# A change to a kernel

A Trainium2 kernel in raw Bass. Each change is traced through the code before it is run; then its result is given, and at the end why.

## The inputs

From the reference program:

~~~python
D_MODEL = 2048
BATCH = 1
SEQ = 256
DEPTH = 1
DEC_BATCH = 8
DEC_SEQ = 1
PAST_LEN = 1024
PAGE_SIZE = 128
M_HEADS = 4
M_DK = 256
M_DV = 256
M_CHUNK = 64
A_HEADS = 16
A_KV_HEADS = 4
A_HEAD_DIM = 64
A_GROUP = A_HEADS // A_KV_HEADS
WINDOW = 128
A_BLOCK = WINDOW
M_QK_W = M_HEADS * M_DK
M_V_W = M_HEADS * M_DV
A_Q_W = A_HEADS * A_HEAD_DIM
A_KV_W = A_KV_HEADS * A_HEAD_DIM
SPLIT_SIZES = (M_QK_W, M_QK_W, M_V_W, M_V_W, M_HEADS, M_HEADS, A_Q_W, A_KV_W, A_KV_W)
IN_COLS = 2 * M_QK_W + 2 * M_V_W + 2 * M_HEADS + A_Q_W + 2 * A_KV_W
MIX_WIDTH = M_V_W + A_Q_W
N_GROUPS = 4
EXPERTS_PER_GROUP = 8
N_EXPERTS = N_GROUPS * EXPERTS_PER_GROUP
TOP_K = 2
D_EXPERT = 512
MOE_BLOCK = 128
PLE_DIM = 256
EPS = 1e-6
kernel_name = 'hymba_mlstm_swa_hmoe_step'
_drawn_inputs = setup_inputs
def setup_inputs(seed: int = 0) -> dict:
    key = jax.random.key(seed)
    ks = jax.random.split(key, 32)
    f32 = jnp.float32
    def nrm(k, shape, scale):
        return jax.random.normal(k, shape, f32) * scale
    D = D_MODEL
    return {
        'x_prompt': nrm(ks[0], (BATCH, SEQ, D), 1.0),
        'x_sample': nrm(ks[1], (DEC_BATCH, DEC_SEQ, D), 1.0),
        'p_prompt': nrm(ks[2], (DEPTH, BATCH, SEQ, PLE_DIM), 1.0),
        'p_sample': nrm(ks[3], (DEPTH, DEC_BATCH, DEC_SEQ, PLE_DIM), 1.0),
        'state_mlstm_C': nrm(ks[4], (DEPTH, DEC_BATCH, M_HEADS, M_DV, M_DK), 0.1),
        'state_mlstm_n': nrm(ks[5], (DEPTH, DEC_BATCH, M_HEADS, M_DK), 0.5),
        'state_mlstm_m': nrm(ks[6], (DEPTH, DEC_BATCH, M_HEADS), 1.0),
        'state_swa_k': nrm(ks[7], (DEPTH, DEC_BATCH, WINDOW, A_KV_HEADS, A_HEAD_DIM), 1.0),
        'state_swa_v': nrm(ks[8], (DEPTH, DEC_BATCH, WINDOW, A_KV_HEADS, A_HEAD_DIM), 1.0),
        'g_mix': 1.0 + nrm(ks[9], (DEPTH, D), 0.05),
        'w_in': nrm(ks[10], (DEPTH, D, IN_COLS), D ** -0.5),
        'b_igate': nrm(ks[11], (DEPTH, M_HEADS), 0.1),
        'b_fgate': 3.0 + 3.0 * jax.random.uniform(ks[12], (DEPTH, M_HEADS), f32),
        'g_mh': 1.0 + nrm(ks[13], (DEPTH, M_V_W), 0.05),
        'attn_sinks': nrm(ks[14], (DEPTH, A_HEADS), 0.5),
        'w_out': nrm(ks[15], (DEPTH, MIX_WIDTH, D), MIX_WIDTH ** -0.5),
        'g_ffn': 1.0 + nrm(ks[16], (DEPTH, D), 0.05),
        'w_router_g': nrm(ks[17], (DEPTH, D, N_GROUPS), D ** -0.5),
        'b_router_g': nrm(ks[18], (DEPTH, N_GROUPS), 0.01),
        'w_router_e': nrm(ks[19], (DEPTH, D, N_EXPERTS), D ** -0.5),
        'b_router_e': nrm(ks[20], (DEPTH, N_EXPERTS), 0.01),
        'w_gate': nrm(ks[21], (DEPTH, N_EXPERTS, D, D_EXPERT), D ** -0.5),
        'w_up': nrm(ks[22], (DEPTH, N_EXPERTS, D, D_EXPERT), D ** -0.5),
        'w_down': nrm(ks[23], (DEPTH, N_EXPERTS, D_EXPERT, D), D_EXPERT ** -0.5),
        'g_ple': 1.0 + nrm(ks[24], (DEPTH, D), 0.05),
        'w_ple_gate': nrm(ks[25], (DEPTH, D, D), D ** -0.5),
        'w_ple_proj': nrm(ks[26], (DEPTH, PLE_DIM, D), PLE_DIM ** -0.5),
        'g_final': 1.0 + nrm(ks[27], (D,), 0.05),
    }
def setup_inputs(seed=0):
    import zlib
    import numpy as np
    out = dict(_drawn_inputs(seed))
    spreads = {}
    factors = {'attn_sinks': 4.213, 'b_router_g': 3.329, 'b_router_e': 3.255, 'g_ple': 6.6}
    for name, (base, spread) in spreads.items():
        noise = np.random.default_rng([zlib.crc32(name.encode()), seed]).standard_normal(out[name].shape)
        drawn = base * np.exp(spread * noise) if base else spread * noise
        out[name] = __import__('jax').numpy.asarray(drawn.astype(out[name].dtype))
    for name, factor in factors.items():
        out[name] = (out[name] * factor).astype(out[name].dtype)
    return out
~~~

## The kernel

This version passes the check below. Parts that the changes do not touch are left out, as marked.

~~~python
from collections import namedtuple
from contextlib import ExitStack
import numpy as np
import concourse.bass as bass
from concourse import mybir
F32 = mybir.dt.float32
F32R = mybir.dt.float32r
I32 = mybir.dt.int32
ALU = mybir.AluOpType
ACT = mybir.ActivationFunctionType
AX = mybir.AxisListType.X
P = 128
D = 2048
KD = D // P
SEQ, NS = 256, 8
NT = SEQ + NS
TILES = ((0, P), (P, P), (SEQ, NS))
MH, DK = 4, 256
AH, KV, HD = 16, 4, 64
WIN = 128
NG, NE, EPG = 4, 32, 8
# ... lines 22 to 27 left out
GW = 512
CK = 4
NCH = KD // CK
SLOTS = 32
# ... lines 32 to 36 left out
EI = 2
# ... lines 38 to 66 left out
    def link(ins):
        engine.wait_ge(counted.sem, counted.inc(ins))
# ... lines 69 to 72 left out
        self.ps = ctx.enter_context(nc.psum_tensor("ps", [P, 8, 512], F32))
        self.act_chain = Counted(self.sem("act_chain"))
        self.dve_chain = Counted(self.sem("dve_chain"))
# ... lines 76 to 90 left out
        used, _, last = core.chunks[q - NCH]
# ... lines 92 to 101 left out
    nc, ps = core.nc, core.ps
    g, c, last = core.chunks[q]
# ... lines 104 to 124 left out
def act_banks(core, act, g, dst, func=ACT.Copy):
# ... lines 126 to 133 left out
            core.nc.vector.tensor_copy(dst(j), core.ps[:, j, 0:NT]).then_inc(core.copied["V"], 1)
def mix_project(core, w, hT, mixT, pT, m, ctx):
    nc, ps = core.nc, core.ps
    S = lambda name, shape, dt=F32: core.sb(name, shape, dt, ctx)
# ... lines 138 to 160 left out
    core.first_spent = range(min(x.num for x in q.values()), max(x.num for x in q.values()) + 1)
    first, after = 0, core.first_chunk[A_GROUPS]
    with nc.Block() as block:
        @block.gpsimd
        def _(pool):
# ... lines 166 to 171 left out
            pool.sem_inc(q["n_consts"], 1)
            link(nc.gpsimd.memset(wg8[:], 0.0))
            link(nc.gpsimd.memset(core.ones[:], 1.0))
            pool.sem_inc(q["n_ones"], 1)
# ... lines 176 to 178 left out
            pool.sem_inc(q["n_zero"], 1)
# ... lines 180 to 184 left out
            pool.sem_inc(q["n_gate_fold"], 1)
# ... lines 186 to 190 left out
            pool.sem_inc(q["m_causal"], 1)
# ... lines 192 to 302 left out
        def _(dve):
# ... lines 304 to 335 left out
                V.tensor_tensor(pT[:, GROUP_TILES[0] + j, :], ps[:, j, 0:NT], r_wide[:], ALU.mult).then_inc(core.copied["V"], 1)
# ... lines 337 to 356 left out
            V.tensor_scalar(arow[:, 2, :], arow[:, 2, :], DK ** -0.5, None, ALU.mult).then_inc(q["m_arow"], 1)
# ... lines 358 to 373 left out
            dve.sem_inc(q["m_diag"], 1)
# ... lines 375 to 384 left out
def attention(core, w, out, hT, pT, mixT, ctx):
    nc, ps = core.nc, core.ps
    S = lambda name, shape, dt=F32: core.sb(name, shape, dt, ctx)
# ... lines 388 to 401 left out
    first, after = core.first_chunk[A_GROUPS], core.first_chunk[A_GROUPS + X_GROUPS]
# ... lines 403 to 408 left out
    core.spent = range(min(x.num for x in q.values()), max(x.num for x in q.values()) + 1)
    def span(b):
        return 128 * (b + 1)
    with nc.Block() as block:
        @block.gpsimd
        def _(pool):
# ... lines 415 to 423 left out
            pool.sem_inc(q["a_const"], 1)
        @block.sync
        def _(sp):
            sp.dma_start(sinks[:], w["attn_sinks"].to_broadcast([P, AH])).then_inc(q["a_sinks"], 16)
            for i, name in enumerate(("state_swa_k", "state_swa_v")):
                rows = w[name][0].rearrange("b s h d -> s b (h d)")
                for a, b in ((0, 112), (112, 127)):
                    sp.dma_start(kv[a:b, i, :, :], rows[a + 1:b + 1]).then_inc(q["a_win"], 16)
# ... lines 432 to 535 left out
        def _(act):
# ... lines 537 to 539 left out
            def turned(u):
# ... lines 541 to 546 left out
                nc.scalar.activation(dst, src, ACT.Copy).then_inc(q["a_turned"], 1)
# ... lines 548 to 568 left out
            for i in range(2):
                nc.scalar.activation(kT[:, i::2, P - 1], pT[:, AK0 + i, SEQ:NT], ACT.Copy).then_inc(q["s_kcopy"], 1)
# ... lines 571 to 574 left out
            nc.scalar.activation(spT, ps[:, 6:8, :].rearrange("p a (b c) -> p (a b) c", c=P), ACT.Copy).then_inc(q["s_pT"], 1)
# ... lines 576 to 585 left out
        def _(dve):
# ... lines 587 to 639 left out
            twice = lambda x: x.rearrange("p b (o d) -> p b o d", o=1).to_broadcast([P, NS, 2, HD])
# ... lines 641 to 645 left out
def load_state(core, sp, w, cst, b):
    src = w["state_mlstm_C"][0, b].rearrange("h (v p) k -> p (h v) k", p=P)
    sp.dma_start(cst[:, b % C_SLOTS, :].rearrange("p (t k) -> p t k", k=DK), src).then_inc(core.state_landed[b % C_SLOTS], 16)
def mlstm(core, w, out, hT, pT, mixT, m, ctx):
    nc, ps = core.nc, core.ps
    S = lambda name, shape, dt=F32: core.sb(name, shape, dt, ctx)
# ... lines 652 to 654 left out
    skq = spare[0:NS, 0:2 * MH * DK].rearrange("p (i c) -> p i c", i=2)
    vaug = S("vaug", [P, 2, MH, DK + 1])
    kq = S("kq", [P, 2, 2, MH * DK])
    n0 = S("n0", [NS, MH, DK])
# ... lines 659 to 662 left out
    prods = S("prods", [P, 2, DK])
    junk = S("junk", [P, DK])
    et, cols, col, sg, tab, mend, cst = m["et"], m["cols"], m["col"], m["sg"], m["tab"], m["mend"], m["cst"]
    names = ("m_ones m_nstate m_rowsT m_rows m_st m_wt m_num m_den m_root m_hh m_hT m_mix "
             "m_diag2 m_tab2T m_rows_out m_kq0 m_kq1 m_cdec m_cnew m_num2 m_sqs m_ssum "
             "m_stored m_cstored m_nrec m_nq").split()
    q = {n: core.sem(n, ctx) for n in names}
    core.last_spent = range(min(x.num for x in q.values()), max(x.num for x in q.values()) + 1)
    first_group = A_GROUPS + X_GROUPS
    first, after = core.first_chunk[first_group], core.first_chunk[first_group + 2 + O_GROUPS]
# ... lines 673 to 675 left out
    with nc.Block() as block:
        @block.gpsimd
        def _(pool):
            link = chain(pool, core.pool_chain)
            pool.sem_clear(core.spent)
            link(nc.gpsimd.memset(vaug[:, :, :, DK:DK + 1], 1.0))
            pool.sem_inc(q["m_ones"], 1)
            wide = lambda i: sg[:, i, :].rearrange("p (h o) -> p h o", o=1).to_broadcast([NS, MH, DK])
# ... lines 684 to 686 left out
            link(nc.gpsimd.tensor_tensor(n0[:], n0[:], wide(6), ALU.mult))
            pool.wait_ge(q["m_rows_out"], 16)
            link(nc.gpsimd.tensor_tensor(kk, kk, wide(7), ALU.mult))
            link(nc.gpsimd.tensor_tensor(kk, kk, n0[:], ALU.add))
            pool.sem_inc(q["m_nrec"], 1)
            nc.gpsimd.tensor_tensor(n0[:], kk, qq, ALU.mult).then_inc(q["m_nq"], 1)
        @block.sync
        def _(sp):
            def spread(b):
                src = core.kq_rows[b:b + 1, :].to_broadcast([P, 2 * MH * DK])
# ... lines 697 to 707 left out
            for b in range(NS):
                sp.wait_ge(q["m_cnew"], 8 * (b + 1))
                dst = out["sample_C"][0, b].rearrange("h (v p) k -> p (h v) k", p=P)
                sp.dma_start(dst, cst[:, b % C_SLOTS, :].rearrange("p (t k) -> p t k", k=DK)).then_inc(q["m_cstored"], 16)
# ... lines 712 to 732 left out
        def _(pe):
            def turn(n):
                tile, off, t = jobs[n]
                t0, rows = TILES[t]
                if n >= 4:
                    pe.wait_ge(q["m_rows"], n - 3)
                for i in range(4):
                    last = nc.tensor.transpose(ps[0:rows, 4 + n % 4, i * P:(i + 1) * P],
                                               pT[:, tile + off + i, t0:t0 + rows], core.ident[:])
# ... lines 742 to 753 left out
            def values(h):
# ... lines 755 to 757 left out
                for t in range(2):
                    for s in range(t + 1):
                        lhs = et[:, h, t * P:(t + 1) * P] if s == 0 else et[:, h, 256:384]
                        last = nc.tensor.matmul(ps[:, 6 + t, 0:DK + 1], lhs, vaug[:, s, h, :],
# ... lines 762 to 793 left out
            nc.tensor.matmul(ps[:, 5, 480:512], core.ones[0:NS, :], diag[:].rearrange("p b h -> p (b h)"),
# ... lines 795 to 811 left out
            for v in range(2):
                last = nc.tensor.matmul(ps[:, 4, 480:512], core.ones[:], v4[:, v], start=(v == 0), stop=(v == 1))
# ... lines 814 to 816 left out
        def _(act):
            link = chain(act, core.act_chain)
            def copy_rows(n):
                tile, off, t = jobs[n]
                act.wait_ge(q["m_rowsT"], n + 1)
                rows = TILES[t][1]
                src = ps[0:rows, 4 + n % 4, :]
# ... lines 824 to 827 left out
                else:
                    dst = vaug[:, t, off // 2:off // 2 + 2, 0:DK]
                    src = src.rearrange("p (h c) -> p h c", h=2)
                nc.scalar.activation(dst, src, ACT.Copy).then_inc(q["m_rows"], 1)
            def decay(b):
                act.wait_ge(core.state_landed[b % C_SLOTS], 16 * (b // C_SLOTS + 1))
                for h in range(MH):
                    c = cst[:, b % C_SLOTS, h * 512:(h + 1) * 512]
                    nc.scalar.activation(c, c, ACT.Copy, scale=tab[:, 0, b, h:h + 1]).then_inc(q["m_cdec"], 1)
# ... lines 837 to 853 left out
            for b in range(2):
                for h in range(MH):
                    link(nc.scalar.activation(junk[:], hh[:, b, h, :], ACT.Square, accum_out=col[:, 3, b * MH + h:b * MH + h + 1]))
            nc.scalar.activation(col[:, 4, :], col[:, 3, :], ACT.Sqrt, scale=1.0 / DK, bias=core.eps[:]).then_inc(q["m_root"], 1)
# ... lines 858 to 865 left out
            nc.scalar.activation(vd[:, 0:4, :], ps[:, 4, 480:512].rearrange("p (h b) -> p h b", h=MH), ACT.Sqrt,
                                 scale=1.0 / DK, bias=core.eps[:]).then_inc(q["m_root"], 1)
            partial(3)
        @block.vector
        def _(dve):
# ... lines 871 to 873 left out
            def weigh(h):
                dve.wait_ge(q["m_st"], h + 1)
                V.scalar_tensor_tensor(et[:, h], ps[:, 4 + h % 2, 0:384], DK ** -0.5, et[:, h],
                                       ALU.mult, ALU.mult).then_inc(q["m_wt"], 1)
            def divide(h):
                dve.wait_ge(q["m_num"], h + 1)
                for b in range(2):
                    i = b * MH + h
                    den, rec = col[:, 1, i:i + 1], col[:, 2, i:i + 1]
                    link(V.tensor_copy(rec, ps[:, 6 + b, DK:DK + 1]))
# ... lines 884 to 886 left out
                    V.tensor_scalar(hh[:, b, h, :], ps[:, 6 + b, 0:DK], rec, None, ALU.mult).then_inc(q["m_den"], 1)
            def weighted_values():
                dve.wait_ge(q["m_hT"], 8)
                V.tensor_copy(core.end_cols[:], cols[:, 2])
                for h in range(MH):
                    for b in range(2):
                        V.tensor_scalar(hh[:, b, h, :], vaug[:, b, h, 0:DK], cols[:, 2, b, h:h + 1], None, ALU.mult)
            def sample_state(b):
                dve.wait_ge(q[f"m_kq{b % 2}"], 16 * (b // 2 + 1))
                for t in range(8):
                    h = t // 2
                    c = cst[:, b % C_SLOTS, t * DK:(t + 1) * DK]
                    if t % 2 == 0:
                        dve.wait_ge(q["m_cdec"], b * MH + h + 1)
                    V.scalar_tensor_tensor(c, kq[:, b % 2, 0, h * DK:(h + 1) * DK], vd[:, t, b:b + 1], c,
                                           ALU.mult, ALU.add).then_inc(q["m_cnew"], 1)
            def sample_values(b):
                for t in range(8):
# ... lines 905 to 909 left out
                    V.tensor_tensor_reduce(prods[:, n % 2, :], cst[:, b % C_SLOTS, t * DK:(t + 1) * DK],
                                           kq[:, b % 2, 1, h * DK:(h + 1) * DK], 1.0, 0.0,
# ... lines 912 to 930 left out
            link(V.tensor_reduce(sg[:, 9, :], n0[:], AX, ALU.add))
# ... lines 932 to 934 left out
            eye = core.ident[0:NS, 0:NS].rearrange("p (b o) -> p b o", o=1).to_broadcast([NS, NS, MH])
            V.tensor_tensor(diag[:], eye, sg[:, 9, :].rearrange("p (o h) -> p o h", o=1).to_broadcast([NS, NS, MH]),
# ... lines 937 to 954 left out
            dve.sem_inc(q["m_hh"], 1)
# ... lines 956 to 975 left out
            link(V.tensor_tensor(num[:], num[:], core.gcols[:, 16:24].rearrange("p (j o) -> p j o", o=1).to_broadcast([P, 8, NS]),
# ... lines 977 to 979 left out
def dispatch_sems(core):
    names = ("chunk_used rank_moved hot_ready pick_step picked x_gathered flag_ready "
             "gathered x_turned x_copied x_back x_back_made gain_landed gu_copied gate_folded up_folded sig_ready "
             "h_step h_ready y_copied_act y_copied_dve sel_step sel_ready sum_made sum_taken pe_tick dve_tick extra_landed0 extra_landed1 early_landed pp_ready pp_copied passes_done slow_added late_ready late_turned late_rows first_steps").split()
    return {n: core.sem(n) for n in names}
def one_hot(core, dve, rt, shared, rank):
    return core.nc.vector.tensor_tensor(rt["hot"][:], rt["slot"][:].rearrange("p (o s) -> p o s", o=1).to_broadcast([P, 6, SLOTS]),
                                 rank.rearrange("p (m o) -> p m o", o=1).to_broadcast([P, 6, SLOTS]), ALU.is_equal)
def pick_slots(core, dve, rt, shared, ix, column):
    V = core.nc.vector
    V.tensor_tensor(rt["both"][:], rt["hot"][:], rt["pick_r"][:, :, column].to_broadcast([P, 6, SLOTS]), ALU.mult
                    ).then_inc(shared["pick_step"], 1)
    dve.wait_ge(shared["pick_step"], ix + 1)
    V.tensor_tensor(rt["mine"][:], rt["both"][:, 0:3, :], rt["both"][:, 3:6, :], ALU.add).then_inc(shared["picked"], 1)
def gather_slots(core, pe, rt, shared, ix):
    nc, ps = core.nc, core.ps
    pe.wait_ge(shared["picked"], ix + 1)
    pe.sem_inc(shared["pe_tick"], 1)
    for t, (_, n) in enumerate(TILES):
        for a in range(4):
            last = nc.tensor.matmul(ps[a * SLOTS:(a + 1) * SLOTS, 2, :], rt["mine"][0:n, t, :],
                                    core.x_res[0:n, t, a * GW:(a + 1) * GW], start=(t == 0), stop=(t == 2))
    last.then_inc(shared["x_gathered"], 1)
def slots_copy(core, act, rt, shared, ix):
    act.wait_ge(shared["x_gathered"], ix + 1)
    core.nc.scalar.activation(rt["xe"][:], core.ps[:, 2, :], ACT.Copy).then_inc(shared["gathered"], 1)
def x_copy(core, dve, rt, shared, ix):
    dve.wait_ge(shared["x_turned"], ix + 2)
    gain = rt["gain"][:].rearrange("p i (k o) -> p k i o", o=1).to_broadcast([P, EK, EI, SLOTS])
# ... lines 1009 to 1011 left out
def choose_rows(core, dve, rt, shared, j, first):
    V, acc = core.nc.vector, core.acc
    V.tensor_tensor(acc["both"].rearrange("p m (q s) -> p m q s", q=4),
                    rt["hot"][:].rearrange("p m (o s) -> p m o s", o=1).to_broadcast([P, 6, 4, SLOTS]),
                    rt["pick_w"][:, :, first].rearrange("p m (q o) -> p m q o", o=1).to_broadcast([P, 6, 4, SLOTS]), ALU.mult
                    ).then_inc(shared["sel_step"], 1)
    dve.wait_ge(shared["sel_step"], j + 1)
    V.tensor_tensor(acc["mine"], acc["both"][:, 0:3, :], acc["both"][:, 3:6, :], ALU.add).then_inc(shared["sel_ready"], 1)
def rows_turn(core, pe, shared, j):
    nc, ps, mine = core.nc, core.ps, core.acc["mine"]
# ... lines 1022 to 1024 left out
    for t, (t0, n) in enumerate(TILES):
        last = nc.tensor.transpose(ps[:, 5, t0:t0 + n], mine[0:n, t, :], core.ident[0:n, 0:n])
# ... lines 1027 to 1031 left out
    nc, ps, acc = core.nc, core.ps, core.acc
# ... lines 1033 to 1039 left out
    V, ps, acc = core.nc.vector, core.ps, core.acc
# ... lines 1041 to 1046 left out
    nc, ps = core.nc, core.ps
# ... lines 1048 to 1053 left out
def x_take_back(core, act, shared):
    for f in range(KD):
        act.wait_ge(shared["x_back_made"], f + 1)
        core.nc.scalar.activation(core.acc["x"][:, f, :], core.ps[:, (5, 6, 7)[f % 3], 0:NT], ACT.Copy).then_inc(shared["x_back"], 1)
def late_rows_turn(core, pe, shared, i):
    nc, ps, mine = core.nc, core.ps, core.acc["mine"]
# ... lines 1060 to 1063 left out
    for t, (t0, n) in enumerate(TILES):
        last = nc.tensor.transpose(ps[:, 5, t0:t0 + n], mine[0:n, t, :], core.ident[0:n, 0:n])
# ... lines 1066 to 1071 left out
def y_copy(core, engine, copy, a, q, copied):
    copy(core.acc["y"][q * SLOTS:(q + 1) * SLOTS, a * GW:(a + 1) * GW], core.ps[a * SLOTS:(a + 1) * SLOTS, 4, :]
# ... lines 1074 to 1081 left out
    nc, ps = core.nc, core.ps
# ... lines 1083 to 1089 left out
def ple_copy(core, act, shared, g):
    for f in range(4 * g, 4 * g + 4):
        act.wait_ge(shared["pp_ready"], f + 1)
        core.nc.scalar.activation(ple_place(core, f), core.ps[:, (5, 6, 7)[f % 3], 0:NT], ACT.Copy).then_inc(shared["pp_copied"], 1)
def route(core, w, out, part, mixT, space, rt, shared, ctx):
    nc, ps = core.nc, core.ps
    S = lambda name, shape, dt=F32: core.sb(name, shape, dt, ctx)
# ... lines 1097 to 1101 left out
    br = S("br", [P, NL])
    both_halves = S("logit_fold", [P, NL])
    lg = S("lg", [P, 3, NL])
    a, b4 = S("ra", [P, 3, NG]), S("rb", [P, 3, NG])
    el, pick = S("el", [P, 3, NE]), S("pick", [P, 2, 3, NE])
    both, before = S("both", [P, 4, NE]), S("before", [P, 3, NE])
    taken = rt["hot"][:].rearrange("p m s -> p (m s)")[:, 0:6 * NE].rearrange("p (m e) -> p m e", m=6)
    c = S("rc", [P, 10, 3])
    down4, down32 = S("down4", [P, NG]), S("down32", [P, NE])
    valid = S("valid", [P, 1])
    ss, r = S("ffn_ss", [P, 3, 4]), S("ffn_r", [P, 3])
    junk, exp_first = S("ffn_junk", [P, GW]), S("exp_first", [P, 1])
# ... lines 1114 to 1120 stand in the diff
    vw = core.raw[:, NCH, :].rearrange("p (b h k) -> p b h k", b=2, h=MH)
    ktok = core.raw[:, NCH + 1, :].rearrange("p (b c) -> p b c", b=2)
    flat = part[:].rearrange("p k t -> p (k t)")
    cout = [tail["pps"][:]] + [flat[:, c:c + 2 * DK] for c in (2560, 3072, 3584)]
    state_bank = (3, 7, 1, 4)
    def pool(pool):
        link = chain(pool, core.pool_chain)
        G = nc.gpsimd
        pool.sem_clear(core.last_spent)
        pool.wait_ge(q["r_xT"], 16)
        for k in range(8):
            G.tensor_tensor(part[:, k, :], part[:, k, :], oT[:, k, :], ALU.add).then_inc(q["r_added"], 1)
        pool.wait_ge(q["r_wr_landed"], 16)
        link(G.tensor_tensor(wr, wr, core.gcols[:, 24:40].rearrange("p (k o) -> p k o", o=1).to_broadcast([P, KD, WIDE]),
                             ALU.mult))
        pool.sem_inc(q["r_wr"], 1)
        for k in range(8, KD):
            G.tensor_tensor(part[:, k, :], part[:, k, :], oT[:, k, :], ALU.add).then_inc(q["r_added"], 1)
        link(G.memset(both[:, 3, :], 0.0))
# ... lines 1140 to 1142 left out
        link(G.affine_select(out=valid[:], in_=valid[:], compare_op=ALU.is_gt, fill=0.0, base=NS, pattern=[[0, 1]],
                             channel_multiplier=-1))
        link(G.memset(lg[:, 2, :], 0.0))
        link(G.iota(rt["slot"][:], pattern=[[1, SLOTS]], base=0, channel_multiplier=0, allow_small_or_imprecise_dtypes=True))
        link(G.iota(rt["level"][:], pattern=[[SLOTS, PASSES]], base=0, channel_multiplier=0, allow_small_or_imprecise_dtypes=True))
        link(G.memset(both_halves[:], 0.0))
        for h in range(2):
            own = slice(h * WIDE, h * WIDE + 32)
            link(G.tensor_copy(both_halves[own, 0:32], core.ident[own, own]))
            own = slice(h * WIDE + 32, h * WIDE + 64)
            link(G.tensor_copy(both_halves[own, 32:NL], core.ident[own, own][:, 0:NL - 32]))
        link(G.memset(rt["pick_r"][:, :, NE:NE + 1], 0.0))
        for b in range(4):
            own = slice(b * SLOTS, (b + 1) * SLOTS)
            link(G.tensor_copy(rt["fold"][own, :], core.ident[own, own]))
        pool.sem_inc(q["r_const"], 1)
    def sync(sp):
# ... lines 1160 to 1171 left out
        sp.dma_start(br[:, 0:NG], w["b_router_g"].to_broadcast([P, NG])).then_inc(q["r_br"], 16)
        sp.dma_start(br[:, NG:NL], w["b_router_e"].to_broadcast([P, NE])).then_inc(q["r_br"], 16)
# ... lines 1174 to 1191 left out
        sp.wait_ge(q["r_state"], MH)
        sp.wait_ge(q["r_nT"], 1)
        item(EXTRA, 1)
    def tensor(pe):
# ... lines 1196 to 1205 left out
        def logits(g, tiles=range(4)):
            if g == 0:
                pe.wait_ge(q["r_wr"], 1)
            for k in (4 * g + i for i in tiles):
                own = slice(k % 2 * WIDE, (k % 2 + 1) * WIDE)
# ... lines 1211 to 1213 left out
        def state(h, b):
            for v in range(2):
                last = nc.tensor.matmul(ps[:, state_bank[h], v * DK:(v + 1) * DK], vw[:, b, h, v * P:(v + 1) * P],
                                        ktok[:, b, h * DK:(h + 1) * DK], start=(b == 0 and v == 0),
                                        stop=(b == 1), skip_group_check=True)
            if b == 1:
                last.then_inc(q["r_state"], 1)
        def normaliser():
            for b in range(2):
                for h in range(MH):
                    last = nc.tensor.matmul(ps[32 * h:32 * h + 1, 3, 0:DK], core.end_cols[:, b, h:h + 1],
                                            ktok[:, b, h * DK:(h + 1) * DK], start=(b == 0), stop=(b == 1))
            last.then_inc(q["r_nT"], 1)
        pe.sem_inc(shared["chunk_used"], ECH)
        pe.sem_inc(shared["x_turned"], 1)
# ... lines 1229 to 1233 left out
            project_chunk(core, pe, mixT, first + 2 * g + 1)
        for tiles in (range(3), range(3, 4)):
            turn(3, tiles)
            logits(3, tiles)
        state(0, 0)
        pe.wait_ge(q["r_const"], 1)
        pe.wait_ge(q["r_l_copied"], 1)
        for t, (t0, n) in enumerate(TILES):
            last = nc.tensor.matmul(ps[0:n, 0, t * NL:(t + 1) * NL], lT[:, t0:t0 + n], both_halves[:], start=True, stop=True)
        last.then_inc(q["r_folded"], 1)
        state(0, 1)
        state(1, 0)
# ... lines 1246 to 1263 stand in the diff
        for g in range(4):
            own = slice(g * GW, (g + 1) * GW)
            for t in (0, 2):
                n = TILES[t][1]
                act.wait_ge(q["r_turned"], 3 * g + t + 1)
                link(nc.scalar.activation(junk[0:n, :], ps[0:n, 4 + t, :], ACT.Square, accum_out=ss[0:n, t, g:g + 1]))
            if g == 3:
                act.sem_inc(q["r_squared"], 1)
                act.wait_ge(q["r_mean"], 1)
                nc.scalar.activation(r[:], r[:], ACT.Sqrt).then_inc(q["r_root"], 1)
# ... lines 1274 to 1294 stand in the diff
    def vector(dve):
        link = chain(dve, core.dve_chain)
        V = nc.vector
        wide = lambda row, n: row.rearrange("p (t o) -> p t o", o=1).to_broadcast([P, 3, n])
        over = lambda row, n: row.rearrange("p (o e) -> p o e", o=1).to_broadcast([P, 3, n])
        V.memset(ss[:], 1.0).then_inc(q["r_ss"], 1)
        def square(g):
            dve.wait_ge(q["r_turned"], 3 * g + 2)
            rows1 = core.x_res[:, 1, g * GW:(g + 1) * GW]
            V.tensor_copy(rows1, ps[:, 5, :]).then_inc(q["r_taken1"], 1)
            dve.wait_ge(q["r_taken1"], g + 1)
            link(V.tensor_tensor_reduce(rt["xe"][:], rows1, rows1, 1.0, 0.0, ALU.mult, ALU.add, ss[:, 1, g:g + 1]))
        for g in range(4):
# ... lines 1308 to 1312 left out
                V.tensor_tensor(oT[:, 4 * g + j, :], ps[:, j, 0:NT], part[:, 4 * g + j, :], ALU.add).then_inc(core.copied["V"], 1)
# ... lines 1314 to 1317 left out
        link(V.tensor_reduce(r[:], ss[:], AX, ALU.add))
# ... lines 1319 to 1326 left out
        gl, le = lg[:, :, 0:NG], lg[:, :, NG:NL]
        def first_max(src, n, top, onehot, tmp, down):
            link(V.tensor_reduce(top, src, AX, ALU.max))
            link(V.tensor_tensor(tmp, src, wide(top, n), ALU.is_equal))
            link(V.tensor_tensor(tmp, tmp, over(down[:], n), ALU.mult))
            link(V.tensor_reduce(c[:, 9, :], tmp, AX, ALU.max))
            link(V.tensor_tensor(onehot, tmp, wide(c[:, 9, :], n), ALU.is_equal))
        first_max(gl, NG, c[:, 0, :], b4[:], a[:], down4)
        link(V.tensor_scalar(b4[:], b4[:], 1.0, BIG, ALU.subtract, ALU.mult))
        link(V.tensor_tensor(el[:].rearrange("p t (g e) -> p t g e", g=NG), le.rearrange("p t (g e) -> p t g e", g=NG),
                             b4[:].rearrange("p t (g o) -> p t g o", o=1).to_broadcast([P, 3, NG, EPG]), ALU.add))
        first_max(el[:], NE, c[:, 3, :], pick[:, 0], both[:, 0:3, :], down32)
        link(V.scalar_tensor_tensor(el[:], pick[:, 0], -2.0 * BIG, el[:], ALU.mult, ALU.add))
# ... lines 1340 to 1360 stand in the diff
        x_copy(core, dve, rt, shared, 0)
        dve.wait_ge(q["r_exp1"], 1)
        link(V.tensor_reduce(c[:, 1, :], a[:], AX, ALU.add))
        link(V.reciprocal(c[:, 2, :], c[:, 1, :]))
        dve.wait_ge(q["r_exp2"], 1)
        link(V.tensor_scalar(c[:, 6, :], c[:, 5, :], 1.0, None, ALU.add))
        link(V.reciprocal(c[:, 7, :], c[:, 6, :]))
        link(V.tensor_tensor(rt["wt"][:, 0, :], c[:, 7, :], c[:, 2, :], ALU.mult))
        link(V.tensor_tensor(rt["wt"][:, 1, :], rt["wt"][:, 0, :], c[:, 5, :], ALU.mult))
        link(V.tensor_tensor(rt["pick_w"][:].rearrange("p (i t) e -> p i t e", i=2), pick[:],
                             rt["wt"][:].rearrange("p i (t o) -> p i t o", o=1).to_broadcast([P, 2, 3, NE]), ALU.mult))
    return {"pool": pool, "sync": sync, "tensor": tensor, "scalar": scalar, "vector": vector, "extra": extra, "wp_landed": q["r_wp"], "state_stored": (q["r_cstored"], 32 * MH),
            "pin_landed": (q["r_pin"], 16), "free": oT}
def expert_chunk(core, w, m, i, e, at):
    rows = w[("w_gate", "w_up", "w_down")[m]][0]
    rows = rows.rearrange("e (i p k) c -> e i p (k c)", i=EI, p=P)
    return rows[bass.ds(e, 1), i, :, :].rearrange("o p c -> (o p) c"), ring_slot(core, at)
# ... lines 1378 to 1381 left out
def experts(core, w, rt, routing, finish, q, ctx):
    nc, ps = core.nc, core.ps
    S = lambda name, shape, dt=F32: core.sb(name, shape, dt, ctx)
    xe, xT, gu, fold = rt["xe"], rt["xT"], rt["gu"], rt["fold"]
    sig, hid = S("sig", [P, 4, SLOTS]), S("hid", [P, 4, SLOTS])
# ... lines 1387 to 1393 left out
    def passes(engine, first, body, between, after=None):
# ... lines 1395 to 1405 left out
    with nc.Block() as block:
        @block.sync
        def _(sp):
# ... lines 1409 to 1439 left out
            def all_landed():
                sp.wait_ge(q["first_steps"], 32)
                for i in range(EI):
                    sp.wait_ge(landed[2 * EI + i], 16 * FULL)
                    sp.sem_inc(landed[2 * EI + i], 16 * LATE)
# ... lines 1445 to 1451 left out
        def _(act):
            def expert(p, e, n, q4):
                act.wait_ge(q["chunk_used"], n * ECH + ECH + EI)
                nc.scalar.activation(gu[:, 0, :], ps[:, GATE, :], ACT.Copy).then_inc(q["gu_copied"], 1)
                act.wait_ge(q["gate_folded"], n + 1)
                nc.scalar.activation(sig[:], ps[:, GB, 0:4 * SLOTS].rearrange("p (k s) -> p k s", k=4), ACT.Sigmoid
                                     ).then_inc(q["sig_ready"], 1)
                act.wait_ge(q["chunk_used"], n * ECH + ECH + 2 * EI)
                nc.scalar.activation(gu[:, 1, :], ps[:, UP, :], ACT.Copy).then_inc(q["gu_copied"], 1)
                slots_copy(core, act, rt, q, p * (NE + 1) + e + 1)
                act.wait_ge(q["chunk_used"], n * ECH + 2 * ECH)
                copy = lambda dst, src: nc.scalar.activation(dst, src, ACT.Copy)
# ... lines 1464 to 1474 left out
            def late(i):
                for q4 in range(4):
# ... lines 1477 to 1479 left out
                    nc.scalar.activation(gu[:, 0, :], ps[:, GATE, :], ACT.Copy).then_inc(q["gu_copied"], 1)
                    act.wait_ge(q["gate_folded"], e + 1)
                    nc.scalar.activation(sig[:], ps[:, GB, 0:4 * SLOTS].rearrange("p (k s) -> p k s", k=4), ACT.Sigmoid
# ... lines 1483 to 1485 left out
                    nc.scalar.activation(gu[:, 1, :], ps[:, UP, :], ACT.Copy).then_inc(q["gu_copied"], 1)
            def first():
                act.sem_inc(q["y_copied_act"], 2)
# ... lines 1489 to 1497 left out
            def as_if_down():
                act.sem_inc(q["y_copied_act"], 2 * LATE)
# ... lines 1500 to 1505 left out
        def _(dve):
            V = nc.vector
            def hidden(n, dst, ready):
                dve.wait_ge(q["up_folded"], n + 1)
                dve.wait_ge(q["sig_ready"], n + 1)
                V.tensor_tensor(hid[:], ps[:, GB, 0:4 * SLOTS].rearrange("p (k s) -> p k s", k=4), sig[:], ALU.mult
                                ).then_inc(q["h_step"], 1)
                dve.wait_ge(q["h_step"], n + 1)
                V.tensor_tensor(dst, ps[:, GB, 4 * SLOTS:8 * SLOTS].rearrange("p (k s) -> p k s", k=4), hid[:], ALU.mult
                                ).then_inc(ready, 1)
            def four(p, i):
                j = p * groups + i
                for q4 in range(4):
                    e = i * 4 + q4
                    n = p * NE + e
                    pick_slots(core, dve, rt, q, p * (NE + 1) + e + 1, bass.ds(e + 1, 1))
# ... lines 1522 to 1532 left out
            def late(i):
                for q4 in range(4):
                    e = i * 4 + q4
                    pick_slots(core, dve, rt, q, e + 1, bass.ds(e + 1, 1))
# ... lines 1537 to 1542 left out
            def first():
                dve.sem_inc(q["sum_taken"], SUMS)
                dve.sem_inc(q["late_ready"], 1)
                dve.sem_inc(q["late_rows"], 1)
# ... lines 1547 to 1550 left out
            def body(p):
# ... lines 1552 to 1556 left out
                pick_slots(core, dve, rt, q, p * (NE + 1), slice(0, 1))
# ... lines 1558 to 1561 left out
                dve.sem_inc(q["dve_tick"], 1)
            def as_if_down():
                dve.sem_inc(q["h_ready"], LATE)
                dve.sem_inc(q["y_copied_dve"], 2 * LATE)
                dve.sem_inc(q["sum_taken"], LATE // 4 * SUMS)
            def all_added():
                dve.sem_inc(q["slow_added"], 1)
# ... lines 1569 to 1572 left out
        def _(pe):
            def x_turn(ix):
                pe.wait_ge(q["gathered"], ix + 1)
                pe.sem_inc(q["pe_tick"], 1)
# ... lines 1577 to 1583 left out
            def project(m, i, n):
# ... lines 1585 to 1593 left out
                for k in range(EK):
                    own = slice(k % 4 * SLOTS, (k % 4 + 1) * SLOTS)
# ... lines 1596 to 1603 left out
                    last = nc.tensor.matmul(ps[own, (GATE, UP)[m], :], xT[:, k, i * SLOTS:(i + 1) * SLOTS],
# ... lines 1605 to 1607 left out
            def folded(m, n, whole=True):
                pe.wait_ge(q["gu_copied"], 2 * n + (m + 1))
                for j in range(4):
                    if whole:
                        rows = gu[:, m, :].rearrange("p (i r k) -> p i k r", i=EI, k=2)[:, j // 2, j % 2]
                    else:
                        rows = gu[:, m, j * P:(j + 1) * P]
                    last = nc.tensor.matmul(ps[:, GB, (m * 4 + j) * SLOTS:(m * 4 + j + 1) * SLOTS], rows, fold[:], start=True, stop=True)
                last.then_inc(q[("gate_folded", "up_folded")[m]], 1)
            def down(n):
                pe.wait_ge(q["h_ready"], n + 1)
                pe.wait_ge(q["y_copied_act"], n * 2 + 2)
                for i in range(EI):
                    pe.wait_ge(landed[2 * EI + i], n * 16 + 16)
                    for k in range(2):
                        for a in range(4):
                            last = nc.tensor.matmul(ps[a * SLOTS:(a + 1) * SLOTS, YB, :], hid[:, 2 * i + k, :],
# ... lines 1625 to 1627 left out
            def four(p, i, ple=False, back=False):
                j = p * groups + i
                for q4 in range(4):
# ... lines 1631 to 1639 left out
                    gather_slots(core, pe, rt, q, p * (NE + 1) + e + 1)
# ... lines 1641 to 1654 left out
            def late(i):
                for q4 in range(4):
# ... lines 1657 to 1663 left out
                    gather_slots(core, pe, rt, q, e + 1)
# ... lines 1665 to 1678 left out
            def body(p):
                pe.wait_ge(q["x_copied"], p * (NE + 1))
                gather_slots(core, pe, rt, q, p * (NE + 1))
# ... lines 1682 to 1688 left out
            def as_if_down():
                late_done()
                pe.sem_inc(q["chunk_used"], 2 * LATE)
                pe.sem_inc(q["sum_made"], LATE // 4 * SUMS)
            def passes_done():
                pe.wait_ge(q["slow_added"], 1)
                pe.sem_inc(q["passes_done"], 1)
# ... lines 1696 to 1710 left out
def finish_stage(core, w, shared, out_y):
    nc, ps, acc = core.nc, core.ps, core.acc
    x, late_h, late_rowsT, scaled = acc["x"], acc["late_h"], acc["late_rowsT"], acc["scaled"]
    rows = core.x_res[:].rearrange("p t c -> p (t c)")
    pre = rows[:, 0:KD * NT].rearrange("p (n t) -> p n t", t=NT)
    gate = [rows[:, (KD + 2 * i) * NT:(KD + 2 * i + 2) * NT].rearrange("p (n t) -> p n t", t=NT) for i in range(3)]
# ... lines 1717 to 1721 left out
    junk = spare[:, 7 * NT:7 * NT + 1]
    NC = D // CW
    GROUPS, PAIRS, LAST = LATE // 4, KD // 2, NC - 1
    names = ("down_done y_taken sums_done block_ready x_added x_scaled squared totalled gate_done gate_taken "
             "logit_ready gate_ready x_updated y_squared y_weighted t_scaled t_total t_root t_ready t_done t_stored").split()
# ... lines 1727 to 1743 left out
    def wide(row):
        return row.rearrange("p (o t) -> p o t", o=1).to_broadcast([P, 2, NT])
# ... lines 1746 to 1773 left out
    def tensor(pe):
        def down(c, j):
# ... lines 1776 to 1782 left out
            for k in range(4):
                for i in range(4):
                    l = 4 * j + i
                    last = nc.tensor.matmul(ps[i * SLOTS:(i + 1) * SLOTS, Y_BANKS[n % 2], 0:CW], late_h[:, 4 * l + k, :],
# ... lines 1787 to 1815 left out
        def most_total():
            pe.wait_ge(q["totalled"], LAST)
            for f in range(CK2):
                nc.tensor.matmul(ps[:, FIRST_TOTAL, 0:NT], core.ones[:], total[:, f, :], start=(f == 0), stop=False)
        def first_total():
            pe.wait_ge(q["squared"], NC)
            for f in range(CK2):
                last = nc.tensor.matmul(ps[:, FIRST_TOTAL, 0:NT], core.ones[:], squares[LAST % 2][:, f, :], start=False, stop=(f == CK2 - 1))
            last.then_inc(q["t_total"], 1)
        def last_total(i):
            pe.wait_ge(q["y_squared"], i + 1)
            for f in range(2):
                last = nc.tensor.matmul(ps[:, LAST_TOTAL, 0:NT], core.ones[:], squares[i % 2][:, f, :],
# ... lines 1829 to 1863 left out
    def scalar(act):
        def bounced(c, j):
            n = c * GROUPS + j
            act.wait_ge(q["down_done"], n + 1)
            if n >= 2:
                before = n - 2
                if before % GROUPS == GROUPS - 1:
                    act.wait_ge(q["block_ready"], CK2 * (before // GROUPS + 1))
                else:
                    act.wait_ge(q["sums_done"], before // GROUPS * (GROUPS - 1) + before % GROUPS + 1)
            nc.scalar.activation(bounce[n % 2], ps[:, Y_BANKS[n % 2], 0:CW], ACT.Copy).then_inc(q["y_taken"], 1)
# ... lines 1875 to 1893 left out
        def weigh(i):
            for f in (2 * i, 2 * i + 1):
                nc.scalar.activation(pre[:, f, :], x[:, f, :], ACT.Copy, scale=core.gcols[:, 56 + f:57 + f]).then_inc(q["y_weighted"], 1)
# ... lines 1897 to 1925 left out
    def vector(dve):
        link = chain(dve, core.dve_chain)
        V = nc.vector
# ... lines 1929 to 1940 left out
        def taken(c, n):
# ... lines 1942 to 1956 left out
        def rooted_logits(i):
            own = pre[:, 2 * i:2 * i + 2, :]
            dve.wait_ge(q["logit_ready"], i + 1)
            V.tensor_tensor(own, own, wide(root), ALU.mult).then_inc(q["t_scaled"], 1)
# ... lines 1961 to 1983 left out
        for i in range(PAIRS):
            own = slice(2 * i, 2 * i + 2)
            dve.wait_ge(q["y_weighted"], 2 * i + 2)
            V.tensor_tensor(x[:, own, :], pre[:, own, :], wide(root), ALU.mult).then_inc(q["t_done"], 1)
# ... lines 1988 to 1996 left out
def build(nc, w, out):
    with ExitStack() as ctx:
        core = Core(nc, ctx, projection_groups())
        core.laid_chunks = w["mix_chunks"]
        core.raw = core.sb("raw", [P, RAW, 2048])
        core.x_res = core.sb("x_res", [P, 3, D])
        core.gain_row = core.sb("gain_row", [P, D])
        core.state_landed = [core.sem(f"state_landed{i}") for i in range(C_SLOTS)]
        core.amax_rows = nc.dram_tensor("amax_rows", (MH, SEQ), F32, kind="Internal").ap()
        core.kq_rows = nc.dram_tensor("kq_rows", (NS, 2 * MH * DK), F32, kind="Internal").ap()
        core.ident, core.ones = core.sb("ident", [P, P]), core.sb("ones", [P, P])
        core.upper, core.gcols = core.sb("upper", [P, P]), core.sb("gcols", [P, 72])
        core.eps, core.early = core.sb("eps", [P, 1]), core.sb("early", [P, EK * GW])
        core.end_cols = core.sb("end_cols", [P, 2, MH])
        core.more = core.sb("more", [P, RAW, 2048])
# ... lines 2012 to 2014 left out
        with ExitStack() as mix:
            S = lambda name, shape: core.sb(name, shape, F32, mix)
# ... lines 2017 to 2026 left out
        core.gate_landed = 16 * (len(core.chunks) // NCH) + 16
        core.expert_landed = [core.sem(f"expert_landed{i}") for i in range(ECH)]
        rt = {"slot": core.sb("slot", [P, SLOTS]), "level": core.sb("level", [P, PASSES]), "wt": core.sb("wt_tok", [P, 2, 3]),
              "rank": core.sb("rank", [P, 6]), "pick_w": core.sb("pick_w", [P, 6, NE]), "hot": core.sb("hot", [P, 6, SLOTS]),
              "both": core.sb("both_slots", [P, 6, SLOTS]), "mine": core.sb("mine", [P, 3, SLOTS]),
              "pick_r": core.sb("pick_r", [P, 6, NE + 1]), "flag": core.sb("flag", [1, PASSES], I32),
              "fold": core.sb("fold", [P, SLOTS]), "gain": core.sb("ffn_gain", [P, EI, EK]), "xe": core.sb("xe", [P, GW])}
        space = core.sb("space", [P, 2080])
        core.wp = [pair[:, 0:D], space[:, 0:D]]
# ... lines 2036 to 2040 left out
        core.pinT = core.sb("pinT", [P, 2, NT])
        core.tail = {"pps": core.sb("pps", [P, GW])}
# ... lines 2043 to 2061 left out
def kernel(**inputs):
# ... lines 2063 to 2077 left out
    for group in projection_groups():
        rows = np.asarray(inputs[group.weights])[0, group.k0 * P:group.k1 * P, group.col:group.col + GW]
# ... lines 2080 to 2087 left out
    laid.update((name, inputs[name]) for name in _INS)
# ... lines 2089 to 2100 left out
~~~

## The check

Each version is built for the chip and then run in the instruction-level simulator with its race detector on. The run must end, and the outputs must be finite and agree with the reference within bounds. A version can fail by a data race, a semaphore race, a deadlock, NaN or inf, wrong values, a read of memory that it has not written, or a refusal by the build. The simulator fills memory that was never written with NaN and refuses most reads of bytes that still belong to an earlier tile.

## Change 1, to the kernel above

~~~diff
--- before.py
+++ after.py
@@ -1114,7 +1114,7 @@
     extra = [[oT[:].rearrange("p k t -> p (k t)")[:, 0:4096]], [core.gain_row[:], mixT[:].rearrange("p k t -> p (k t)")[:, D + 64:2 * D + 64]]]
     names = ("r_xT r_added r_ss r_wr_landed r_wr r_br r_pin r_wp r_const r_squared r_turned r_taken r_taken1 r_logits "
              "r_l_copied r_folded r_mean r_root r_in1 r_in2 r_exp1 r_exp2 "
-             "r_rank r_before r_ranked r_state r_c r_nT r_n r_cstored").split()
+             "r_rank r_before r_counted r_ranked r_state r_c r_nT r_n r_cstored").split()
     q = {n: core.sem(n) for n in names}
     first_group = A_GROUPS + X_GROUPS + 2 + O_GROUPS
     first = core.first_chunk[first_group]
@@ -1246,18 +1246,22 @@
         state(1, 1)
         state(2, 0)
         state(2, 1)
+        pe.wait_ge(q["r_c"], 1)
+        normaliser()
         pe.wait_ge(q["r_rank"], 1)
-        nc.tensor.matmul(ps[:, 0, P:2 * P], core.upper[:], both[:].rearrange("p t e -> p (t e)"), start=True, stop=False)
-        pe.wait_ge(q["r_before"], 1)
-        nc.tensor.matmul(ps[:, 0, P + NE:2 * P], core.ones[:], before[:].rearrange("p t e -> p (t e)"), start=False, stop=True
-                         ).then_inc(q["r_ranked"], 1)
+        rows = both[:, 0:3, :].rearrange("p t e -> p (t e)")
+        nc.tensor.matmul(ps[:, 0, P:P + 3 * NE], core.upper[:], rows, start=True, stop=False)
+        for t in range(2):
+            for u in range(t + 1, 3):
+                last = nc.tensor.matmul(ps[:, 0, P + u * NE:P + (u + 1) * NE], core.ones[:], both[:, t, :], start=False, stop=(t == 1))
+        last.then_inc(q["r_ranked"], 1)
         pe.wait_ge(q["r_taken"], 8)
         pe.wait_ge(q["r_taken1"], 4)
         state(3, 0)
+        gather_slots(core, pe, rt, shared, 0)
         state(3, 1)
-        gather_slots(core, pe, rt, shared, 0)
-        pe.wait_ge(q["r_c"], 1)
-        normaliser()
+        pe.wait_ge(q["r_before"], 1)
+        nc.tensor.matmul(ps[:, 0, 2 * P:2 * P + NE], core.ones[:], before[:, 2, :], start=True, stop=True).then_inc(q["r_counted"], 1)
     def scalar(act):
         link = chain(act, core.act_chain)
         act.wait_ge(q["r_ss"], 1)
@@ -1274,21 +1278,23 @@
             for t in (0, 2):
                 n = TILES[t][1]
                 nc.scalar.activation(core.x_res[0:n, t, own], ps[0:n, 4 + t, :], ACT.Copy).then_inc(q["r_taken"], 1)
-        for h in range(MH):
+        def state_out(h):
             act.wait_ge(q["r_state"], h + 1)
             nc.scalar.activation(cout[h], ps[:, state_bank[h], :], ACT.Copy).then_inc(q["r_c"], 1)
+            act.wait_ge(q["r_c"], h + 1)
+            act.dma_start(out["prompt_C"][0, 0, h].rearrange("(v p) k -> p v k", p=P),
+                          cout[h].rearrange("p (v k) -> p v k", v=2)).then_inc(q["r_cstored"], 16)
+        for h in range(MH - 1):
+            state_out(h)
+        act.wait_ge(q["r_nT"], 1)
+        for h in range(MH):
+            nc.scalar.activation(junk[32 * h:32 * h + 1, 0:DK], ps[32 * h:32 * h + 1, 3, 0:DK], ACT.Copy).then_inc(q["r_n"], 1)
         slots_copy(core, act, rt, shared, 0)
+        state_out(MH - 1)
         act.wait_ge(q["r_in1"], 1)
         nc.scalar.activation(a[:], a[:], ACT.Exp).then_inc(q["r_exp1"], 1)
         act.wait_ge(q["r_in2"], 1)
         nc.scalar.activation(c[:, 5, :], c[:, 5, :], ACT.Exp).then_inc(q["r_exp2"], 1)
-        act.wait_ge(q["r_nT"], 1)
-        for h in range(MH):
-            nc.scalar.activation(junk[32 * h:32 * h + 1, 0:DK], ps[32 * h:32 * h + 1, 3, 0:DK], ACT.Copy).then_inc(q["r_n"], 1)
-        act.wait_ge(q["r_c"], MH)
-        for h in range(MH):
-            act.dma_start(out["prompt_C"][0, 0, h].rearrange("(v p) k -> p v k", p=P),
-                          cout[h].rearrange("p (v k) -> p v k", v=2)).then_inc(q["r_cstored"], 16)
         act.wait_ge(q["r_n"], MH)
         for h in range(MH):
             act.dma_start(out["prompt_n"][0, :, h, :], junk[32 * h:32 * h + 1, 0:DK]).then_inc(q["r_cstored"], 16)
@@ -1340,21 +1346,26 @@
         first_max(el[:], NE, c[:, 4, :], pick[:, 1], both[:, 0:3, :], down32)
         link(V.tensor_tensor(both[:, 0:3, :], pick[:, 0], pick[:, 1], ALU.add))
         dve.sem_inc(q["r_rank"], 1)
+        link(V.tensor_tensor(rt["pick_r"][:, :, 0:NE].rearrange("p (i t) e -> p i t e", i=2), pick[:],
+                             r[:].rearrange("p (o t u) -> p o t u", o=1, u=1).to_broadcast([P, 2, 3, NE]), ALU.mult))
+        link(V.tensor_tensor(c[:, 9, :], rt["pick_r"][:, 0:3, 0], rt["pick_r"][:, 3:6, 0], ALU.add))
+        dve.wait_ge(q["r_ranked"], 1)
+        ranks = ps[:, 0, P:P + 3 * NE].rearrange("p (t e) -> p t e", t=3)
+        link(V.tensor_tensor(rt["mine"][:], rt["slot"][:].rearrange("p (o s) -> p o s", o=1).to_broadcast([P, 3, SLOTS]),
+                             ranks[:, :, 0:1].to_broadcast([P, 3, SLOTS]), ALU.is_equal))
+        V.tensor_tensor(rt["mine"][:], rt["mine"][:], wide(c[:, 9, :], SLOTS), ALU.mult).then_inc(shared["picked"], 1)
+        dve.sem_inc(shared["pick_step"], 1)
+        ranks = ps[:, 0, P:P + 3 * NE].rearrange("p (o e) -> p o e", o=1).to_broadcast([P, 2, 3 * NE])
+        link(V.tensor_tensor(taken.rearrange("p (i t) e -> p i (t e)", i=2), ranks, pick[:].rearrange("p i t e -> p i (t e)"), ALU.mult))
         link(V.tensor_tensor(before[:, 1, :], both[:, 0, :], both[:, 1, :], ALU.add))
-        V.tensor_copy(before[:, 0, :], both[:, 0, :])
         link(V.scalar_tensor_tensor(before[:, 2, :], both[:, 2, :], valid[:], before[:, 1, :], ALU.mult, ALU.add))
         dve.sem_inc(q["r_before"], 1)
-        link(V.tensor_tensor(rt["pick_r"][:, :, 0:NE].rearrange("p (i t) e -> p i t e", i=2), pick[:],
-                             r[:].rearrange("p (o t u) -> p o t u", o=1, u=1).to_broadcast([P, 2, 3, NE]), ALU.mult))
-        dve.wait_ge(q["r_ranked"], 1)
-        ranks = ps[:, 0, P:P + 3 * NE].rearrange("p (o e) -> p o e", o=1).to_broadcast([P, 2, 3 * NE])
-        link(V.tensor_tensor(taken.rearrange("p (i t) e -> p i (t e)", i=2), ranks, pick[:].rearrange("p i t e -> p i (t e)"), ALU.mult))
         link(V.tensor_reduce(rt["rank"][:], taken, AX, ALU.add))
         link(one_hot(core, dve, rt, shared, rt["rank"][:]))
-        pick_slots(core, dve, rt, shared, 0, slice(0, 1))
         V.tensor_tensor(a[:], gl, wide(c[:, 0, :], NG), ALU.subtract).then_inc(q["r_in1"], 1)
         V.tensor_tensor(c[:, 5, :], c[:, 4, :], c[:, 3, :], ALU.subtract).then_inc(q["r_in2"], 1)
-        link(V.tensor_reduce(c[:, 8, 0:1], ps[:, 0, P + 3 * NE:2 * P], AX, ALU.max))
+        dve.wait_ge(q["r_counted"], 1)
+        link(V.tensor_reduce(c[:, 8, 0:1], ps[:, 0, 2 * P:2 * P + NE], AX, ALU.max))
         V.tensor_tensor(rt["flag"][:], c[0:1, 8, 0:1].to_broadcast([1, PASSES]), rt["level"][0:1, :], ALU.is_gt
                         ).then_inc(shared["flag_ready"], 1)
         dve.wait_ge(shared["gain_landed"], 16)
~~~

### Trace

1. Hunks, in order.
 - Names: one more semaphore, `r_counted`.
 - PE: `normaliser()` (bank 3) moves up behind `state(2, 1)`. The rank matmuls shrink to bank 0 columns 128:224 plus three `ones` products. `gather_slots` 0 (bank 2) goes between `state(3, 0)` and `state(3, 1)` (bank 4). A count matmul writes bank 0 columns 256:288.
 - ACT: `state_out` copies and stores each head. The `r_n` copies move before `slots_copy`, and head 3 moves after it.
 - DVE: `pick_r` moves up. `mine` for expert 0 comes straight from the ranks. `pick_slots` 0 becomes inline code with `picked` and a bare `pick_step` increment. `before[:, 0]` is dropped, and the flag reads columns 256:288.

2. Semaphore names. `r_counted` is incremented once, by the count matmul, and waited once, by `dve.wait_ge(q["r_counted"], 1)`. The total of semaphores in use cannot be formed, since several lists are left out; growth is one.

3. Rank arithmetic. Before: `upper` over 128 columns, then `ones` times `before[:, 0:3]` added at blocks 1, 2 and 3.
 - Now `upper` covers blocks 0 to 2. Then t=0,u=1 adds the sum of tile 0 to block 1. t=0,u=2 adds tile 0 to block 2. t=1,u=2 adds tile 1 to block 2.
 - The earlier `before[:, 0]` was `both[:, 0]`, and the row added to block 2 was `both0+both1`, so the results agree.
 - The last block was the total with `valid`; the count matmul forms it from `before[:, 2, :]` = both2·valid + before1, and before1 is still written and linked first.

4. PSUM flags in bank 0. The `upper` matmul has `start=True`, clears bank 0's bits in four quadrants and sets 128:224. The three `ones` matmuls fall inside those columns without start, so they add, as the Trainium skill's PSUM page states.
 - Could block 1, whose last write has `stop=False`, upset anything? On hardware stop has no effect. The earlier code also left block 0 without a stop of its own and passed. The final matmul of the series carries `stop=True`.
 - The count matmul's `start=True` clears bits, not data, and nothing adds onto ranks afterwards. Columns 256:288 lie inside the 512-column bank.

5. Can the count matmul collide with a DVE read of bank 0? DVE reads ranks twice: the `is_equal` into `mine`, and `taken`. Both are wrapped in `link`, which waits for completion. `dve.sem_inc(q["r_before"], 1)` follows them and the two linked `before` writes. PE waits for `r_before`, so both reads are over. The next read, of columns 256:288, waits for `r_counted`. Earlier logit reads from bank 0 lie ahead of `r_rank`, which the `upper` matmul waits for. No collision.

6. The new `mine`.
 - Old: the sum over i of (slot == rank_i) · pick_r_i[expert 0].
 - New: (slot == ranks[t, 0]) · (pick_r[t, 0] + pick_r[3+t, 0]). A token chooses expert 0 at most once, since the second maximum subtracts `2.0 * BIG` at the first pick. If it did, its rank_i is the sum of ranks · pick, which is ranks[t, 0]. If not, the factor is 0.
 - `pick_r` is linked before `c[:, 9, :]`, that is linked before use, and `mine` is linked before its in-place multiply. Shapes: [P,3] strided sums, then [P,3,32] with one PSUM input. Legal on DVE.
 - Are all bytes finite? All 128 partitions of ranks are written by M=128 matmuls. `r` comes from `ss`, memset to 1.0. `slot` is written by pool before `r_const`; the DVE's own wait stands in left-out lines, but `down32` from the same pool section is already used in `first_max`.

7. Counters. `picked` reaches 1 at the multiply and `gather_slots` 0 waits for 1. `pick_step` reaches 1 by `dve.sem_inc`. The next `pick_slots` (ix 1) increments to 2 and waits for 2. The bare increment sits ahead of it on the same queue, so 2 cannot be reached without that multiply. `rt["both"]` is not written for ix 0, but ix 1 writes it before reading.

8. Overwrite of `mine` by ix 1: DVE runs `x_copy` 0 first, which waits `x_turned` 2, and that transpose follows `gathered`, which follows `x_gathered`. The reads are over.

9. `taken` aliases `rt["hot"]`: written, linked, reduced, linked, then `one_hot` overwrites. `c[:, 9, :]` and `a` are free after the linked `first_max`. Nothing stale.

10. The earlier normaliser. It writes bank 3, which holds head 0. `pe.wait_ge(q["r_c"], 1)` can be met first only by the copy of h=0, as ACT issues that first in a FIFO. So bank 3 is empty by then. ACT reads bank 3 again only after `r_nT`.

11. Deadlock walk.
 - ACT: `state_out(0)` to `state_out(2)` need `r_state` 1 to 3, all issued on PE before or at `state(2, 1)`. `r_nT` needs `r_c` 1 only. `slots_copy` needs the gather, which needs `picked`, which needs `r_ranked`, which needs `r_rank`. PE's `r_taken` 8 and `r_taken1` 4 come from code ahead of these. `state_out(3)` needs `state(3, 1)`, behind the gather. `r_in1` and `r_in2` come from DVE ahead of its `r_counted` wait.
 - DVE at `r_counted` needs PE past `state(3, 1)` and `r_before`, already given. No cycle.

12. `state(3, 0)` and `state(3, 1)` with the gather between: bank 4 against bank 2. The gather's start clears bank 2 only, so bank 4's sum survives. `x_res` is complete, because both taken waits precede the gather.

13. Head 3's copy now follows `slots_copy`, so `gathered` no longer implies that bank 4 has been read. Who writes bank 4 next? `y_copy` reads bank 4, so the down products go there. `down(0)` waits `h_ready`, given by DVE after `sig_ready`, a later ACT instruction behind `state_out(3)` on its FIFO. Ordered. The bank of `x_turn` is in left-out lines; with 4 holding y and 2 the gather, nothing printed puts it in bank 4.

14. Sync waits `r_state` 4, then `r_nT`. Formerly `r_nT` came last on PE, after the gather. Now `r_state` 4 comes after both the gather and the normaliser, so the pair still covers them. Only the count matmul remains, reading `ones` and `before`.

15. Stores. Each DMA of `cout[h]` waits `r_c` h+1, given in order by ACT's own copies. `r_cstored` is 4·16 + 4·16 = 128 = `32 * MH`. `junk` rows for `prompt_n` are kept: `slots_copy` writes `xe`, and `r_n` 4 is still waited before those DMAs. DVE's use of `xe` in `square` is linked and long before `picked`.

16. Weighing: no fault found. The riskiest new access is the count matmul writing bank 0 beside DVE's rank reads, closed by `pe.wait_ge(q["r_before"], 1)` after linked reads. Second is bank 4's delayed copy, closed by ACT order through `sig_ready`, with `x_turn`'s bank unseen. The forecast is a pass.

Verdict before the run: it passes the check (chance of passing: 82 in 100).

### Result

The version passed the check.

## Why change 1 passed

A near version failed with a data race:

~~~text
PsumBankConflict: PSUM bank conflict (core 0): PE WRITE(ps) and the earlier DVE READ(ps) both use PSUM bank 0, partitions 0-31, and nothing orders them: the earlier instruction is DVE instruction #520 and engine PE is only synchronized with DVE instructions through #519.
Prior Instruction I-4165 : DVE TensorTensor out=[dt.float32@hot_set:[[192, 128], [1, 192]]] in=[dt.float32@ps_set+128:[[4096, 128], [0, 2], [1, 96]], dt.float32@pick_set:[[192, 128], [1, 192]]] op=AluOpType.mult  update:S[dve_chain]++1
[cut]
~~~

From that version to this one:

~~~diff
--- before.py
+++ after.py
@@ -1356,9 +1356,9 @@
         V.tensor_tensor(rt["mine"][:], rt["mine"][:], wide(c[:, 9, :], SLOTS), ALU.mult).then_inc(shared["picked"], 1)
         dve.sem_inc(shared["pick_step"], 1)
+        ranks = ps[:, 0, P:P + 3 * NE].rearrange("p (o e) -> p o e", o=1).to_broadcast([P, 2, 3 * NE])
+        link(V.tensor_tensor(taken.rearrange("p (i t) e -> p i (t e)", i=2), ranks, pick[:].rearrange("p i t e -> p i (t e)"), ALU.mult))
         link(V.tensor_tensor(before[:, 1, :], both[:, 0, :], both[:, 1, :], ALU.add))
         link(V.scalar_tensor_tensor(before[:, 2, :], both[:, 2, :], valid[:], before[:, 1, :], ALU.mult, ALU.add))
         dve.sem_inc(q["r_before"], 1)
-        ranks = ps[:, 0, P:P + 3 * NE].rearrange("p (o e) -> p o e", o=1).to_broadcast([P, 2, 3 * NE])
-        link(V.tensor_tensor(taken.rearrange("p (i t) e -> p i (t e)", i=2), ranks, pick[:].rearrange("p i t e -> p i (t e)"), ALU.mult))
         link(V.tensor_reduce(rt["rank"][:], taken, AX, ALU.add))
         link(one_hot(core, dve, rt, shared, rt["rank"][:]))
~~~

The weak place is PSUM bank 0. The count matmul now writes columns 256:288 there, right behind `pe.wait_ge(q["r_before"], 1)`, while DVE reads ranks from columns 128:224 of the same bank. Different columns do not help: the Trainium skill's PSUM page states that two engines on one bank × quadrant collide at any address. So every DVE read of the ranks must be complete before PE has passed its waits: `picked`, in `gather_slots` 0, already covers the `is_equal`, and only `r_before` can cover the product into `taken`.

In this version both are. The `is_equal` into `rt["mine"]` and the product into `taken` are wrapped in `link`, which waits for completion, and both stand above `dve.sem_inc(q["r_before"], 1)`. The flag's read waits for `r_counted`.

The near version had the `taken` product below that increment. PE could then pass its wait while the read was running. The message fits: DVE #520 reads `ps_set+128` with `pick_set` into `hot_set`, and PE is synchronized only through #519. The PE write is likely the count matmul; the cut message does not name its instruction.

Before the change the last rank matmul incremented `r_ranked`, and DVE read only after waiting on it, so no PE write to bank 0 in the printed rank code came after those reads. The rule comes from the skill page and the message. Chip behaviour: not run.

The trace in hindsight. The forecast was right. Step 5 decided it: it counted two DVE reads of the ranks, found both linked above `dve.sem_inc(q["r_before"], 1)`, and set that against PE's wait. The near version's run fails at exactly that order. Step 3's three `ones` products and step 15's 128 for `r_cstored` recount correctly. Step 6 placed the DVE's own wait for `r_const` in lines that are left out, step 5 took the logit reads from left-out lines, and step 13 left the bank of `x_turn` open; the pass shows no conflict there in the simulator. Step 2's unformed semaphore total is settled too: the build accepted one more.

To carry over. When a PE write is added to a PSUM bank × quadrant that DVE is still reading, check that every earlier DVE read of that bank × quadrant, whatever its columns, is complete by the increment that PE waits on.
